# A change to a kernel

A Trainium2 kernel in Tile. Each change is traced through the code before it is run; then its result is given, and at the end why.

## The inputs

From the reference program:

~~~python
D_MODEL = 1024
BATCH = 1
SEQ = 512
DEPTH = 2
D_FF = 2816
GDN_HEADS = 8
GDN_DK = 128
GDN_DV = 128
CONV_K = 4
CHUNK = 64
MLA_HEADS = 8
Q_LORA = 384
KV_LORA = 256
QK_NOPE = 128
QK_ROPE = 64
V_HEAD = 128
ROPE_THETA = 10000.0
Q_BLOCK = 128
EPS = 1e-6
N_MOD = 9
GDN_QK = GDN_HEADS * GDN_DK
GDN_V = GDN_HEADS * GDN_DV
GDN_CONV_C = 2 * GDN_QK + GDN_V
MLA_QK = QK_NOPE + QK_ROPE
IN_SIZES = (GDN_CONV_C, GDN_V, GDN_HEADS, GDN_HEADS, Q_LORA, KV_LORA, QK_ROPE, D_MODEL, D_MODEL)
N_IN = GDN_CONV_C + GDN_V + 2 * GDN_HEADS + Q_LORA + KV_LORA + QK_ROPE + 2 * D_MODEL
kernel_name = 'hybrid_gdn_mla_macaron_adaln'
~~~

The reference program's inputs, by name, type and shape:

~~~text
x: float32 [1, 512, 1024]
c: float32 [1, 1024]
positions: int32 [1, 512]
ada_w: float32 [2, 1024, 9216]
ada_b: float32 [2, 9216]
norm_ffn1: float32 [2, 1024]
ffn1_w1: float32 [2, 1024, 2816]
ffn1_w3: float32 [2, 1024, 2816]
ffn1_w2: float32 [2, 2816, 1024]
norm_mix: float32 [2, 1024]
w_in: float32 [2, 1024, 6864]
gdn_conv: float32 [2, 4, 3072]
gdn_a_log: float32 [2, 8]
gdn_dt_bias: float32 [2, 8]
gdn_out_gain: float32 [2, 128]
mla_q_lat_gain: float32 [2, 384]
mla_kv_lat_gain: float32 [2, 256]
mla_w_q_up: float32 [2, 384, 1536]
mla_w_kv_up: float32 [2, 256, 2048]
mla_q_norm: float32 [2, 192]
mla_k_norm: float32 [2, 192]
w_branch_a: float32 [2, 1024, 1024]
w_branch_b: float32 [2, 1024, 1024]
w_out: float32 [2, 1024, 1024]
norm_ffn2: float32 [2, 1024]
ffn2_w1: float32 [2, 1024, 2816]
ffn2_w3: float32 [2, 1024, 2816]
ffn2_w2: float32 [2, 2816, 1024]
~~~

## The kernel

This version passes the check below. Parts that the changes do not touch are left out, as marked.

~~~python
import math
from contextlib import ExitStack
import concourse.bass as bass
import concourse.tile as tile
from concourse import mybir
from concourse._compat import with_exitstack
F32 = mybir.dt.float32
F32R = mybir.dt.float32r
I32 = mybir.dt.int32
AF = mybir.ActivationFunctionType
ALU = mybir.AluOpType
AX = mybir.AxisListType
P = 128
SEQ = 512
D = 1024
KT = D // P
NT = SEQ // P
DEPTH = 2
DFF = 2816
FT = DFF // P
THIRDS = ((0, 8), (8, 16), (16, 22))
HEADS = 8
NI = HEADS * NT
QL = 3
KL = 2
NOPE = 128
ROPE = 64
QK = NOPE + ROPE
PAIRS = HEADS // 2
EPS = 1e-6
NEG = -1e30
HALVES = ((0, 256), (256, 512))
FULL = ((0, 512),)
FILL_INVERT = (12, 12, 12, 12, 12, 12, 12, 8, 8, 8)
FILL_DELTA = ((0, 2, 2), (2, 2, 2), (2, 2, 2), (2, 2, 2))
FILL_ATTEND = (0, 0, 0, 0, 0, 5, 5, 5)
FILL_ATTEND_LAST = (2,) * 8
NORM_AT = (1, 3)
BEGIN = "kkkwwwwwwkwkkkk"
BEGIN_PE = (1, 2)
WQ, WK, WV, WZ, WLAT, WMISC, WGA, WGB = 0, 8, 16, 24, 32, 37, 38, 46
N_WIN = 54
V_NORM, V_ADAB, V_CONV, V_OG, V_QLG, V_KVG, V_QN, V_KN, V_ALOG, V_DTB, V_QPE, V_KPE = (
    0, 24, 96, 192, 193, 196, 198, 199, 200, 208, 216, 280)
N_VEC = 344
C_ID, C_NEG, C_NEGT, C_INVF = 0, 128, 256, 384
N_CONST = 416
BUFS = {
    "raw": 2, "wlo": 3, "whi": 3, "hhi": 1, "hlo": 1, "A": 2, "O": 8, "M": 1, "L": 5, "c3": 5, "cv": 3, "g": 7,
    "s1": 6, "vec": 2, "mod": 2, "nr": 4, "nv": 4, "sc4": 2, "ssq": 2, "sso": 2, "som": 2, "s2": 2, "mx": 4, "smx": 4,
    "ss": 2, "scl": 2, "rk": 2, "acc": 3, "sm": 2, "sc": 2, "po": 1,
}
ALIGN = {"hhi": 2048, "hlo": 2048, "A": 2048, "kph": 256, "c3": 256, "L": 512, "O": 256, "whi": 256, "wlo": 256}
class Trunk:
    def __init__(self, ctx, tc, aps):
        self.tc = tc
        self.nc = tc.nc
        self.ap = aps
        self.sb = ctx.enter_context(tc.tile_pool(name="sb", bufs=1))
        self.ps = ctx.enter_context(tc.tile_pool(name="ps", bufs=1, space=bass.MemoryType.PSUM))
        self.count = 0
        self.pin = False
        self.units, self.body, self.ahead = [], None, None
        self.queue = []
    def order(self, i):
        return self.tc.keep_in_program_order(i)
    def mm(self, *a, **k):
        i = self.nc.tensor.matmul(*a, **k)
        if self.pin:
            self.tc.keep_in_program_order(i)
    def tr(self, *a, **k):
        i = self.nc.tensor.transpose(*a, **k)
        if self.pin:
            self.tc.keep_in_program_order(i)
    def t(self, tag, shape, dt=F32):
        self.count += 1
        return self.sb.tile(list(shape), dt, tag=tag, name=f"{tag}_{self.count}", bufs=BUFS.get(tag, 1),
                            align_bytes=ALIGN.get(tag))
    def p(self, tag, shape=(P, SEQ)):
        self.count += 1
        return self.ps.tile(list(shape), F32, tag=tag, name=f"{tag}_{self.count}", bufs=BUFS[tag])
    def slab(self, src, n, place=None):
        nc = self.nc
        raw = self.t("raw", [P, 1024])
        hi, lo = place or (self.t("whi", [P, 1024], F32R), self.t("wlo", [P, 1024], F32R))
        nc.sync.dma_start(raw[:, :n], src)
        for a in range(0, n, 512):
            s = slice(a, min(a + 512, n))
            nc.scalar.copy(hi[:, s], raw[:, s])
            nc.vector.tensor_sub(lo[:, s], raw[:, s], hi[:, s].bitcast(F32))
        return hi, lo
    def mm3(self, out, w, x, start, stop):
        nc = self.nc
        self.mm(out, w[0], x[0], start=start, stop=False)
        self.mm(out, w[0], x[1], start=False, stop=False)
        self.mm(out, w[1], x[0], start=False, stop=stop)
    def split(self, hi, lo, src, scale=None):
        nc = self.nc
        if scale is None:
            nc.scalar.copy(hi, src)
            nc.vector.tensor_sub(lo, src, hi.bitcast(F32))
        else:
            nc.scalar.activation(hi, src, AF.Identity, scale=scale)
            nc.vector.scalar_tensor_tensor(lo, src, scale, hi.bitcast(F32), ALU.mult, ALU.subtract)
    def proj(self, out, w, acts, cols=(0, 512), ks=None):
        a, b = cols
        n = len(acts)
        for k in range(n) if ks is None else ks:
            xh, xl = acts[k]
            ws = slice(k * P, (k + 1) * P)
            self.mm3(out[:, a:b], (w[0][:, ws], w[1][:, ws]), (xh[:, a:b], xl[:, a:b]), k == 0, k == n - 1)
    def proj_steps(self, out, w, acts):
        for k in range(len(acts)):
            self.proj(out, w, acts, ks=(k,))
            yield
    def run_unit(self, unit):
        load, body = unit
        for _ in body(load()):
            pass
    def fill(self, n):
        for _ in range(n):
            while True:
                if self.body is None:
                    if not self.units:
                        return
                    load, body = self.units.pop(0)
                    self.body = body(self.ahead or load())
                    self.ahead = self.units[0][0]() if self.units else None
                if next(self.body, 0) != 0:
                    break
                self.body = None
    def fill_all(self):
        while self.units or self.body:
            self.fill(1)
    def hacts(self):
        return [(self.hhi[:, k, :], self.hlo[:, k, :]) for k in range(KT)]
    def setup(self):
        nc = self.nc
        self.one = self.t("ones", [P, 1])
        nc.vector.memset(self.one, 1.0)
        self.ones = self.one[:].to_broadcast([P, P])
        self.x = self.t("M", [P, KT, SEQ])
        self.condb = self.t("L", [P, D])
# ... lines 144 to 146 left out
        nc.sync.dma_start(ct, self.ap["c"])
        nc.sync.dma_start(self.condb, self.ap["crow"].to_broadcast([P, D]))
        self.cond = self.t("cond", [P, KT])
        self.const = self.t("const", [P, N_CONST])
        self.ident = self.const[:, C_ID:C_ID + P]
        self.neg = self.const[:, C_NEG:C_NEG + P]
        self.negt = self.const[:, C_NEGT:C_NEGT + P]
        nc.sync.dma_start(self.ident, self.ap["consts"][:, C_ID:C_ID + P])
        return ct
    def setup_late(self):
        nc = self.nc
        nc.sync.dma_start(self.const[:, P:], self.ap["consts"][:, P:])
        upper = self.t("s1", [P, P])
        nc.sync.dma_start(upper, self.ap["upper"])
        self.upper = self.t("upper", [P, P], F32R)
        nc.vector.tensor_copy(self.upper, upper)
    def rope_tables(self):
        nc = self.nc
        half = ROPE // 2
        n = NT * half
        pi_ = self.t("pos_i", [P, NT], I32)
# ... lines 168 to 195 left out
    def layer_vectors(self, l):
        nc = self.nc
        vec = self.t("vec", [P, N_VEC])
        nc.sync.dma_start(vec, self.ap["vec"][l])
        mod = self.t("mod", [P, 72])
        return vec, mod
    def ada_block(self, l, j, i, mod):
        raw = self.t("L", [P, D])
        self.nc.sync.dma_start(raw, self.ap["ada_w"][l, j, i])
        o = j * KT + i
        self.order(self.nc.vector.scalar_tensor_tensor(raw, raw, 1.0, self.condb, ALU.mult, ALU.mult,
                                                       accum_out=mod[:, o:o + 1]))
    def ada_block_pe(self, i, out):
        raw = self.t("L", [P, KT, P])
        self.nc.sync.dma_start(raw, self.ap["ada_s"][i])
        for k in range(KT):
            self.mm(out, raw[:, k, :], self.cond[:, k:k + 1], start=k == 0, stop=k == KT - 1)
    def ada_chunk(self, l, j, vec, mod):
        def step(i):
            self.ada_block(l, j, i, mod)
            if i == KT - 1:
                o = j * KT
                self.nc.vector.tensor_add(mod[:, o:o + KT], mod[:, o:o + KT], vec[:, V_ADAB + o:V_ADAB + o + KT])
        return [lambda i=i: step(i) for i in range(KT)]
    def tick(self, n=1):
        for _ in range(n):
            if self.queue:
                self.queue.pop(0)()
    def drain(self):
        while self.queue:
            self.queue.pop(0)()
    def set_gain(self, j, vec, mod):
        gain = self.t(f"gain{j}", [P, KT])
        o = (3 * j + 1) * KT
        self.nc.vector.scalar_tensor_tensor(gain, mod[:, o:o + KT], 1.0,
                                            vec[:, V_NORM + j * KT:V_NORM + (j + 1) * KT], ALU.add, ALU.mult)
        return gain
    def set_gate(self, j, mod):
        gate = self.t(f"gate{j}", [P, KT])
        self.nc.vector.tensor_scalar(gate, mod[:, (3 * j + 2) * KT:(3 * j + 3) * KT], 0.5, 0.5, ALU.mult, ALU.add)
        return gate
    def norm_square(self, k, cols):
        nc = self.nc
        a, b = cols
        if k == 0:
            if a == 0:
                self.ss = self.t("g", [P, SEQ])
            nc.scalar.activation(self.ss[:, a:b], self.x[:, k, a:b], AF.Square)
        else:
            sq = self.t("g", [P, SEQ])
            nc.scalar.activation(sq[:, a:b], self.x[:, k, a:b], AF.Square)
            nc.vector.tensor_add(self.ss[:, a:b], self.ss[:, a:b], sq[:, a:b])
    def rsqrt(self, out, a, table=True):
        nc = self.nc
        n = out.shape[-1]
        if table:
            nc.scalar.activation(out, a, AF.Sqrt)
            nc.vector.reciprocal(out, out)
        else:
            nc.vector.tensor_scalar(out.bitcast(I32), a.bitcast(I32), -0.5, float(0x5F3759DF), ALU.mult, ALU.add)
        t = self.t("nr", [P, NI])[:, :n]
        for _ in range(1 if table else 3):
            nc.vector.scalar_tensor_tensor(t, out, -0.5, out, ALU.mult, ALU.mult)
            nc.vector.tensor_mul(t, t, a)
            nc.vector.scalar_tensor_tensor(out, t, 1.5, out, ALU.add, ALU.mult)
    def norm_scale(self, cols):
        nc = self.nc
        a, b = cols
        n = (b - a) // P
        ps = self.p("sm", [P, n, P])
        for i in range(n):
            self.mm(ps[:, i, 0:1], self.ss[:, a + i * P:a + (i + 1) * P], self.one, start=True, stop=True)
        var, rn = self.t("nv", [P, NT])[:, :n], self.t("nv", [P, NT])[:, :n]
        nc.vector.tensor_scalar(var, ps[:, :, 0], 1.0 / D, EPS, ALU.mult, ALU.add)
        self.rsqrt(rn, var, True)
        yield
        rb = self.p("po", [P, n, P])
        for i in range(n):
            self.mm(rb[:, i, :], rn[:, i:i + 1].to_broadcast([P, P]), self.ident, start=True, stop=True)
        yield rb[:].rearrange("p t c -> p (t c)")
    def norm(self, j, gain, mod, cols):
        scale = self.norm_scale(cols)
        for _ in range(2):
            self.pin = cols[0] == 0
            rb = next(scale)
            self.pin = False
            if rb is None:
                yield
        self.norm_apply(j, gain, mod, cols, rb)
    def norm_apply(self, j, gain, mod, cols, rb):
        nc = self.nc
        a, b = cols
        if a == 0:
            self.hhi = self.t("hhi", [P, KT, SEQ], F32R)
            self.hlo = self.t("hlo", [P, KT, SEQ], F32R)
        for k in range(KT):
            h = self.t("g", [P, SEQ])
            sh = mod[:, 3 * j * KT + k:3 * j * KT + k + 1]
            hi, lo = self.hhi[:, k, a:b], self.hlo[:, k, a:b]
            nc.vector.scalar_tensor_tensor(h[:, a:b], self.x[:, k, a:b], gain[:, k:k + 1], rb, ALU.mult, ALU.mult)
            nc.scalar.activation(hi, h[:, a:b], AF.Identity, bias=sh)
            if k % 4 == 1:
                nc.scalar.activation(h[:, a:b], h[:, a:b], AF.Identity, bias=sh)
                nc.gpsimd.tensor_sub(lo, h[:, a:b], hi.bitcast(F32))
            else:
                nc.vector.scalar_tensor_tensor(lo, h[:, a:b], sh, hi.bitcast(F32), ALU.add, ALU.subtract)
    def residual(self, m, ps, gate, cols):
        a, b = cols
        self.nc.vector.scalar_tensor_tensor(self.x[:, m, a:b], ps[:, a:b], gate[:, m:m + 1], self.x[:, m, a:b],
                                            ALU.mult, ALU.add)
    def close(self, get, acts, gate, finish, spare=(), ahead=None):
        late = KT - len(spare)
        for m in range(late):
# ... lines 309 to 311 left out
            self.residual(m, ps, gate, FULL[0])
            if finish is not None:
                finish(m, FULL[0])
            self.tick()
        ws = [get(m, place) for m, place in zip(range(late, KT), spare)]
        if ahead is not None:
            ahead()
        self.tick(len(ws))
        norms = []
        for (a, b), tag in zip(HALVES if ws else (), ("acc", "sc")):
            for m, s in zip(range(late, KT), ws):
# ... lines 323 to 325 left out
                norm = finish(m, (a, b))
                if norms and m - late in NORM_AT:
                    next(norms[0], None)
                if norm is not None:
                    norms.append(norm)
        for norm in norms:
            for _ in norm:
                pass
    def ffn_early(self, l, w):
        return [self.slab(self.ap[f"{w}_{n}"][l, m].rearrange("p k c -> p (k c)"), 1024)
                for n, m in (("w1", 0), ("w3", 0), ("w1", 1))]
    def ffn(self, l, w, gate, finish, early, ahead=None):
# ... lines 338 to 341 left out
        def up_slab(src, m):
            return self.slab(src[l, m].rearrange("p k c -> p (k c)"), 1024)
        def glu(m, ps1, ps3):
# ... lines 345 to 353 left out
            else:
                o = self.t("O", [P, 2, SEQ], F32R)
                hi, lo = o[:, 0, :], o[:, 1, :]
            self.split(hi, lo, s)
            g[m] = (hi, lo)
        def up(m):
            s1 = up_slab(w1, m)
            s3 = up_slab(w3, m)
            ps1, ps3 = self.p("acc"), self.p("sc")
            self.proj(ps1, s1, acts)
            self.proj(ps3, s3, acts)
            glu(m, ps1, ps3)
            if m > 2:
                self.tick(2)
# ... lines 368 to 380 left out
        def first_begun():
            n = len(early) // 2
            s = up_slab(w3, n)
            for m in range(n):
                glu(m, early[2 * m], early[2 * m + 1])
            ps = self.p("sc")
            self.proj(ps, s, acts)
            glu(n, early[2 * n], ps)
            return n + 1
        def down(i):
            k0, k1 = THIRDS[i]
            xs = [g[k] for k in range(k0, k1)]
            get = lambda m, place=None: self.slab(w2[l, m, :, k0:k1, :].rearrange("p k c -> p (k c)"), (k1 - k0) * P,
                                                  place)
            spare = []
            if i == 2:
                for _ in range(2):
                    sp = self.t("A", [P, 4, 1024], F32R)
                    spare += [(sp[:, 0], sp[:, 1]), (sp[:, 2], sp[:, 3])]
            self.close(get, xs, gate, finish if i == 2 else None, spare, ahead if i == 2 else None)
# ... lines 401 to 409 left out
    def conv(self, ps, vec, tile_index, out):
        nc = self.nc
        w = [vec[:, V_CONV + 4 * tile_index + j:V_CONV + 4 * tile_index + j + 1] for j in range(4)]
        acc = self.t("cv", [P, SEQ])
        nc.scalar.activation(acc, ps, AF.Identity, scale=w[3])
        for j in range(3):
            s = 3 - j
            nc.vector.scalar_tensor_tensor(acc[:, s:], ps[:, :SEQ - s], w[j], acc[:, s:], ALU.mult, ALU.add)
        th = self.t("cv", [P, SEQ])
        nc.scalar.activation(th, acc, AF.Tanh, scale=0.5)
        nc.vector.scalar_tensor_tensor(out, th, 1.0, acc, ALU.add, ALU.mult)
    def token_major(self, src):
        ps = self.p("sm", [P, NT, P])
        for c in range(NT):
            self.tr(ps[:, c, :], src[:, c * P:(c + 1) * P], self.ident)
        return ps
    def sum_squares(self, src, out):
        nc = self.nc
        sq = self.t("g", [P, NT, P])
        nc.scalar.activation(sq, src, AF.Square)
        nc.vector.tensor_reduce(out, sq, axis=AX.X, op=ALU.add)
    def win(self, l, m):
        return self.slab(self.ap["w_in"][l, m].rearrange("p k c -> p (k c)"), 1024)
    def gates(self, misc, vec):
# ... lines 434 to 441 left out
        nc.scalar.activation(S3(th), hc(ROPE), AF.Tanh, scale=0.5)
# ... lines 443 to 472 left out
        G = t("G")
# ... lines 474 to 480 left out
    def cum_rows(self, gt, h):
        ps = self.p("sm", [P, NT, P])
        for c in range(NT):
            i = h * NT + c
            for part in ("ghi", "glo"):
                self.mm(ps[:, c, :], gt[part][:, i:i + 1].to_broadcast([P, P]), self.upper,
                                      start=part == "ghi", stop=part == "glo")
        return ps
    def decay(self, gt, h, rows):
        nc = self.nc
        hs = slice(h * NT, (h + 1) * NT)
        e = self.t("g", [P, NT, P])
        nc.vector.tensor_sub(e, rows, gt["G"][:, hs].unsqueeze(2).to_broadcast([P, NT, P]))
        nc.gpsimd.tensor_add(e, e, self.neg.unsqueeze(1).to_broadcast([P, NT, P]))
        nc.scalar.activation(e, e, AF.Exp)
        nc.gpsimd.tensor_mul(e, e, gt["kap"][:, hs].unsqueeze(2).to_broadcast([P, NT, P]))
        return e
# ... lines 498 to 512 left out
    def invert(self, mall, tt):
        nc = self.nc
        B = 32
# ... lines 516 to 540 left out
        QUADS = [(slice(16 * i, 16 * i + 16), 16 * i, slice(a * B, (a + 1) * B), slice((a + 1) * B, (a + 2) * B), i, a)
# ... lines 542 to 563 left out
        for ns, n0, sa, sb_, i, a in reversed(QUADS):
            ps2 = self.p(tags[i], [P, 16, B])
            for n in range(16):
                self.mm(ps2[sa, n, :], pq[sb_, n0 + n, :], yd[sb_, n0 + n, :], start=True, stop=True)
            nc.scalar.activation(tt[sa, ns, sb_], ps2[sa], AF.Copy, scale=-1.0)
        yield
        p2 = [self.t("O", [P, 16, 64]) for _ in range(2)]
        for i in range(2):
            for q in range(2):
                ps = self.p(tags[q], [P, 8, 64])
                for n in range(8):
                    m = 16 * i + 8 * q + n
                    self.mm(ps[64:, n, :], mall[0:64, m, 64:], x64[i][0:64, 8 * q + n, :],
                                     start=True, stop=True)
                nc.vector.tensor_copy(p2[i][64:, 8 * q:8 * q + 8, :], ps[64:])
        yield
        for i in range(2):
            for q in range(2):
                ps2 = self.p(tags[q], [P, 8, 64])
                m0 = 16 * i + 8 * q
                for n in range(8):
                    self.mm(ps2[0:64, n, :], p2[i][64:, 8 * q + n, :], tt[64:, m0 + n, 64:],
                                     start=True, stop=True)
                nc.scalar.activation(tt[0:64, m0:m0 + 8, 64:], ps2[0:64], AF.Copy, scale=-1.0)
    def gdn_units(self, l, h, vec, st):
        nc = self.nc
        acts = self.hacts()
        def qv(i, w):
            if i == 0:
                st["qv"] = self.t("O", [P, 2, SEQ])
            ps = self.p("acc")
            yield from self.proj_steps(ps, w, acts)
            self.conv(ps, vec, (h, 16 + h)[i], st["qv"][:, i, :])
        def z(w):
            ps = self.p("acc")
            yield from self.proj_steps(ps, w, acts)
            zt = self.t("cv", [P, SEQ])
            nc.scalar.activation(zt, ps, AF.Tanh, scale=0.5)
            st["z2"] = self.t("c3", [P, SEQ])
            nc.vector.scalar_tensor_tensor(st["z2"], zt, 1.0, ps, ALU.add, ALU.mult)
        load = lambda m: lambda: self.win(l, m + h)
        return [(load(WQ), lambda w: qv(0, w)), (load(WV), lambda w: qv(1, w)), (load(WZ), z)]
    def gdn_prep(self, l, h, gt, kT, st):
        nc = self.nc
        hs = slice(h * NT, (h + 1) * NT)
        bc = lambda col: col[:, hs].unsqueeze(2).to_broadcast([P, NT, P])
        qT, vT = st["qv"][:, 0, :], st["qv"][:, 1, :]
        e = self.t("g", [P, NT, P])
        nc.sync.dma_start(e, self.ap["spill_e"][l, h])
        kv = self.t("L", [P, 2, NT, P])
        kd, vn = kv[:, 0], kv[:, 1]
        yield
        nc.vector.tensor_mul(vn, self.token_major(vT), bc(gt["nh"]))
        nc.vector.tensor_mul(kd, self.token_major(kT), bc(gt["kd"]))
        yield
        kq = self.p("sm", [P, NT, P])
        for c in range(NT):
            cs = slice(c * P, (c + 1) * P)
            self.mm(kq[:, c, :], kT[:, cs], qT[:, cs], start=True, stop=True)
        nc.vector.tensor_mul(e, kq, e)
        st["ssq"] = self.t("ssq", [P, NT])
        self.sum_squares(self.token_major(qT), st["ssq"])
        st.update(qT=qT, e=e, kd=kd, vn=vn, osb=self.t("g", [P, NT, P]), state=None)
    def gdn_chunk(self, h, c, gt, kT, tt, st):
        nc = self.nc
        i = h * NT + c
        cs = slice(c * P, (c + 1) * P)
        state = st["state"]
        if c:
            ks = self.p("sc", [P, P])
            self.mm(ks, kT[:, cs], state, start=True, stop=True)
            r = self.t("s1", [P, P])
            nc.vector.scalar_tensor_tensor(r, ks, gt["eG"][:, i:i + 1], st["vn"][:, c, :], ALU.mult, ALU.subtract)
            yield
        else:
            yield
            r = st["vn"][:, 0, :]
        vp = self.p("sc", [P, P])
        self.mm(vp, tt[:, i, :], r, start=True, stop=True)
        v = self.t("s1", [P, P])
        nc.vector.tensor_scalar(v, vp, -1.0 if c else 1.0, None, ALU.mult)
        yield
        if c < NT - 1:
            sp = self.p("sc", [P, P])
            self.mm(sp, st["kd"][:, c, :], v, start=True, stop=True)
            new = self.t("s1", [P, P])
            if c:
# ... lines 651 to 656 left out
        if c:
            self.mm(op[:, 0, :], st["qT"][:, cs], state, start=True, stop=True)
        self.mm(op[:, 1, :], st["e"][:, c, :], v, start=True, stop=True)
        if c:
            nc.scalar.activation(o, op[:, 0, :], AF.Copy, scale=gt["eG"][:, i:i + 1])
            nc.vector.tensor_add(o, o, op[:, 1, :])
        else:
            nc.scalar.copy(o, op[:, 1, :])
        if c == 0:
            st["sso"] = self.t("sso", [P, NT])
        nc.scalar.activation(op[:, 0, :], o, AF.Square, accum_out=st["sso"][:, c:c + 1])
        yield
    def gdn_tail(self, st):
        nc = self.nc
# ... lines 671 to 673 left out
        nc.vector.scalar_tensor_tensor(a, a, 1.0 / P, ssq, ALU.mult, ALU.add)
        self.rsqrt(m[:], a[:])
        nc.vector.tensor_mul(osb, osb, m[:].unsqueeze(2).to_broadcast([P, NT, P]))
        yield
        ot = self.p("po")
        for c in range(NT):
            self.tr(ot[:, c * P:(c + 1) * P], osb[:, c, :], self.ident)
        nc.vector.scalar_tensor_tensor(z2, ot, self.ogh, z2, ALU.mult, ALU.mult)
        o = self.t("O", [P, 2, SEQ], F32R)
        self.split(o[:, 0, :], o[:, 1, :], z2)
        st["o"] = (o[:, 0, :], o[:, 1, :])
    def latent_units(self, l, vec, ms, out):
        nc = self.nc
        acts = self.hacts()
        keep = {}
        def unit(i, w):
            ps = self.p("acc")
            yield from self.proj_steps(ps, w, acts)
            s2 = self.t("cv", [P, SEQ])
            nc.scalar.activation(s2, ps, AF.Square)
            if i in (0, QL):
                keep["sq"] = s2
            else:
                nc.vector.tensor_add(keep["sq"], keep["sq"], s2)
            la = self.t("L", [P, 2, SEQ], F32R)
            gcol = V_QLG + i
            self.split(la[:, 0, :], la[:, 1, :], ps, vec[:, gcol:gcol + 1])
            out.append((la[:, 0, :], la[:, 1, :]))
            if i in (QL - 1, QL + KL - 1):
                s = self.p("sm", [P, NT, P])
                for c in range(NT):
                    self.mm(s[:, c, :], keep["sq"][:, c * P:(c + 1) * P], self.ones, start=True, stop=True)
                which = 0 if i < QL else 1
                n = (QL, KL)[which] * P
                nc.vector.tensor_scalar(ms[:, which, :], s[:, :, 0], 1.0 / n, EPS, ALU.mult, ALU.add)
        return [(lambda i=i: self.win(l, WLAT + i), lambda w, i=i: unit(i, w)) for i in range(QL + KL)]
    def rope(self, out, x, a, b, heads):
        nc = self.nc
        half = ROPE // 2
        ab = lambda t, lo, n: t[:, lo:lo + n].unsqueeze(1).to_broadcast([P, heads, n])
        sw, xa = self.t("s1", [P, heads, ROPE]), self.t("s1", [P, heads, ROPE])
        nc.gpsimd.tensor_mul(xa, x, ab(a, 0, ROPE))
        nc.gpsimd.tensor_mul(sw[:, :, 0:half], x[:, :, half:ROPE], ab(b, 0, half))
        nc.gpsimd.tensor_mul(sw[:, :, half:ROPE], x[:, :, 0:half], ab(b, half, half))
        for i in range(2):
            nc.gpsimd.tensor_add(out[:, :, i], xa, sw)
    def rope_gains(self, vec, col, tag):
        nc = self.nc
        half = ROPE // 2
        ab = self.t(tag, [P, 2, NT, ROPE])
        a, b = ab[:, 0], ab[:, 1]
        g1 = vec[:, col:col + half].unsqueeze(1).to_broadcast([P, NT, half])
        g2 = vec[:, col + half:col + ROPE].unsqueeze(1).to_broadcast([P, NT, half])
        nc.gpsimd.tensor_mul(a[:, :, 0:half], self.cos, g1)
        nc.gpsimd.tensor_mul(a[:, :, half:], self.cos, g2)
        nc.gpsimd.tensor_mul(b[:, :, 0:half], self.sin, g2)
        nc.gpsimd.tensor_scalar(b[:, :, 0:half], b[:, :, 0:half], -1.0, None, ALU.mult)
        nc.gpsimd.tensor_mul(b[:, :, half:], self.sin, g1)
        return a, b
    def mla_keys_pe(self, misc, vec):
        nc = self.nc
        ka, kb = self.rope_gains(vec, V_KPE, "g")
        kr = self.t("kr", [P, NT, ROPE])
        sspe = self.t("sspe", [P, NT])
        sq = self.t("g", [P, NT, ROPE])
        nc.scalar.activation(sq, misc[:, :, 0:ROPE], AF.Square)
        nc.vector.tensor_reduce(sspe, sq, axis=AX.X, op=ALU.add)
        half = ROPE // 2
        sw = self.t("g", [P, NT, ROPE])
        nc.gpsimd.tensor_mul(kr, misc[:, :, 0:ROPE], ka)
        nc.gpsimd.tensor_mul(sw[:, :, 0:half], misc[:, :, half:ROPE], kb[:, :, 0:half])
        nc.gpsimd.tensor_mul(sw[:, :, half:], misc[:, :, 0:half], kb[:, :, half:])
        nc.gpsimd.tensor_add(kr, kr, sw)
        return kr, sspe
    def mla_make(self, l, pr, lat, mla, st):
        nc = self.nc
        ql, kl = lat[:QL], lat[QL:]
        A = self.t("A", [P, KT, SEQ])
        two = lambda tag: (lambda t: [t[:, i] for i in range(2)])(self.t(tag, [P, 2, SEQ], F32R))
        one = lambda: [self.t("c3", [P, SEQ], F32R)[:] for _ in range(2)]
        qp, kph, kpl = (two("O"), two("O"), two("O")) if pr % 2 else (one(), two("kph"), one())
        V = A[:, 4:6, :].rearrange("p a b -> p (a b)").rearrange("p (t c) -> p t c", t=NT)
        kraw = A[:, 6:8, :].rearrange("p a b -> p (a b)").rearrange("p (t h d) -> p t h d", t=NT, h=2)
        wq_ap, wkv_ap = self.ap["w_q_up"], self.ap["w_kv_up"]
        wqs = [self.slab(wq_ap[l, pr, :, 0:2, :].rearrange("p k c -> p (k c)"), 4 * QK),
               self.slab(wq_ap[l, pr, :, 2:3, :].rearrange("p k c -> p (k c)"), 2 * QK)]
        wkv = self.slab(wkv_ap[l, pr].rearrange("p k c -> p (k c)"), 1024)
        ss = self.t("ss", [P, 2, NT, 2])
        def query_tail(t, qtm, qr):
            ts_ = slice(t * P, (t + 1) * P)
            tp = self.p("sm", [P, 4, P])
            for i in range(2):
                self.tr(tp[:, i, :], qtm[:, i, 0:NOPE], self.ident)
            for i in range(2):
                self.tr(tp[:, 2 + i, :], qr[:, i].rearrange("p a d -> p (a d)"), self.ident)
            nc.scalar.activation(A[:, 0:2, ts_], tp[:, 0:2, :], AF.Identity, scale=mla["gqk"])
            for i in range(2):
                nc.scalar.copy(qp[i][:, ts_], tp[:, 2 + i, :])
                nc.vector.tensor_sub(qp[i][ROPE:, ts_], tp[ROPE:, 2 + i, :], qp[i][ROPE:, ts_].bitcast(F32))
        tail = None
        for t in range(NT):
            ts_ = slice(t * P, (t + 1) * P)
            ps = self.p("acc", [P, 2, QK])
            p2 = ps[:].rearrange("p h d -> p (h d)")
            for k in range(QL):
                whi, wlo = wqs[k // 2]
                cs = slice((k % 2) * 2 * QK, (k % 2 + 1) * 2 * QK)
                self.mm3(p2, (ql[k][0][:, ts_], ql[k][1][:, ts_]), (whi[:, cs], wlo[:, cs]), k == 0, k == QL - 1)
            qtm = self.t("cv", [P, 2, QK])
            nc.scalar.copy(qtm, ps)
            nc.scalar.activation(ps, ps, AF.Square)
            nc.vector.tensor_reduce(ss[:, 0, t, :], ps, axis=AX.X, op=ALU.add)
            qr = self.t("s2", [P, 2, 2, ROPE])
            self.rope(qr, qtm[:, :, NOPE:QK], mla["qa"][:, t, :], mla["qb"][:, t, :], 2)
            if tail is not None:
                query_tail(*tail)
            tail = (t, qtm, qr)
            pk = self.p("acc")
            for k in range(KL):
                cs = slice(k * 512, (k + 1) * 512)
                self.mm3(pk, (kl[k][0][:, ts_], kl[k][1][:, ts_]), (wkv[0][:, cs], wkv[1][:, cs]), k == 0, k == KL - 1)
            kn = pk[:, 0:256].rearrange("p (h d) -> p h d", h=2)
            nc.vector.tensor_scalar(V[:, t, :], pk[:, 256:512], mla["rkv"][:, t:t + 1], None, ALU.mult)
            nc.scalar.copy(kraw[:, t], kn)
            nc.scalar.activation(kn, kn, AF.Square)
            nc.vector.tensor_reduce(ss[:, 1, t, :], kn, axis=AX.X, op=ALU.add)
            yield
        query_tail(*tail)
        b2 = lambda col: col.unsqueeze(2).to_broadcast([P, NT, 2])
        nc.vector.tensor_scalar(ss[:, 0], ss[:, 0], 1.0 / QK, None, ALU.mult)
        nc.vector.tensor_add(ss[:, 0], ss[:, 0], b2(mla["qms"][:]))
        nc.vector.tensor_mul(ss[:, 1], ss[:, 1], b2(mla["rkv2"][:]))
        nc.vector.tensor_add(ss[:, 1], ss[:, 1], b2(mla["kpe"][:]))
        scl = self.t("scl", [P, 2, NT, 2])
        self.rsqrt(scl[:].rearrange("p a t h -> p (a t h)"), ss[:].rearrange("p a t h -> p (a t h)"))
        nc.vector.tensor_scalar(scl[:, 0], scl[:, 0], QK ** -0.5, None, ALU.mult)
        rk = self.t("rk", [P, NT, 2])
        nc.vector.tensor_mul(rk, scl[:, 1], b2(mla["rkv"][:]))
        for t in range(NT):
            ts_ = slice(t * P, (t + 1) * P)
            kr = kraw[:, t]
            nc.vector.tensor_mul(kr, kr, rk[:, t, :].unsqueeze(2).to_broadcast([P, 2, P]))
            kp = self.t("s2", [P, 2, 2, ROPE])
            for i in range(2):
                nc.vector.tensor_scalar(kp[:, i], mla["kr"][:, t, :].unsqueeze(1).to_broadcast([P, 2, ROPE]),
                                        scl[:, 1, t, i:i + 1], None, ALU.mult)
            tp = self.p("sm", [P, 4, P])
            for i in range(2):
                self.tr(tp[:, i, :], kr[:, i, :], self.ident)
            for i in range(2):
                self.tr(tp[:, 2 + i, :], kp[:, i].rearrange("p a d -> p (a d)"), self.ident)
            nc.vector.tensor_copy(A[:, 2:4, ts_], tp[:, 0:2, :])
            for i in range(2):
                self.split(kph[i][:, ts_], kpl[i][:, ts_], tp[:, 2 + i, :])
        st.update(A=A, V=V, scl=scl, qp=qp, kph=kph, kpl=kpl)
    def attend(self, st, hh, i, out_tag, outs):
        nc = self.nc
        A, V, scl = st["A"], st["V"], st["scl"]
        n = (i + 1) * P
        qs = slice(i * P, n)
        ps = self.p("sc")
        self.mm(ps[:, :n], A[:, hh, qs], A[:, 2 + hh, :n], start=True, stop=False)
        self.mm(ps[:, :n], st["qp"][hh][:, qs], st["kph"][hh][:, :n], start=False, stop=False)
        self.mm(ps[:, :n], st["qp"][hh][:, qs], st["kpl"][hh][:, :n], start=False, stop=True)
        nc.vector.tensor_add(ps[:, qs], ps[:, qs], self.negt)
        mx = self.t("mx", [P, 1])
        nc.vector.tensor_reduce(mx, ps[:, :n], axis=AX.X, op=ALU.max)
        sc = scl[:, 0, i, hh:hh + 1]
        nc.vector.tensor_scalar(mx, mx, sc, -1.0, ALU.mult, ALU.mult)
        pr = self.t("g", [P, SEQ])
        sm = self.t("smx", [P, 1])
        nc.scalar.activation(pr[:, :n], ps[:, :n], AF.Exp, bias=mx, scale=sc, accum_out=sm)
        nc.vector.reciprocal(sm, sm)
        nc.vector.tensor_scalar(pr[:, :n], pr[:, :n], sm, None, ALU.mult)
        yield
        pt = self.p("sm")
        for k in range(i + 1):
            ks = slice(k * P, (k + 1) * P)
            self.tr(pt[:, ks], pr[:, ks], self.ident)
        pT = self.t("g", [P, SEQ])
        nc.scalar.copy(pT[:, :n], pt[:, :n])
        yield
        if i == 0:
            st["po"] = self.p("po")
        po = st["po"]
        for k in range(i + 1):
            self.mm(po[:, qs], V[:, k, hh * P:(hh + 1) * P], pT[:, k * P:(k + 1) * P],
                             start=k == 0, stop=k == i)
        if i == NT - 1:
            o = self.t(out_tag, [P, 2, SEQ], F32R)
            self.split(o[:, 0, :], o[:, 1, :], po)
            outs.append((o[:, 0, :], o[:, 1, :]))
    def mix_early(self, l):
        return [self.win(l, WMISC), self.win(l, WK), self.win(l, WK + 1)]
    def mix(self, l, vec, gate, finish, ws, ahead):
# ... lines 869 to 880 left out
        mT = self.t("cv", [P, SEQ])
        nc.scalar.copy(mT, pp[0])
        misc = self.t("g", [P, NT, ROPE + 2 * HEADS])
        nc.vector.tensor_copy(misc, self.token_major(mT)[:, :, 0:ROPE + 2 * HEADS])
        gt = self.gates(misc, vec)
        for n in ("ssk", "kap", "kd", "nh"):
# ... lines 887 to 897 left out
        hu = [self.gdn_units(l, h, vec, heads[h]) for h in range(HEADS)]
        ms = self.t("ms", [P, 2, NT])
        lat = []
        lat_units = self.latent_units(l, vec, ms, lat)
        units = [lat_units[0], lat_units[1], hu[0][2], hu[1][2], hu[0][0], hu[0][1], hu[1][0], hu[1][1], lat_units[2],
                 hu[2][2], hu[2][0], hu[2][1]]
        for h in (HEADS - 2, HEADS - 1):
            self.run_unit(units.pop(0))
            self.key_system(l, gt, h, kT[h], mall)
        kr, sspe = self.mla_keys_pe(misc, vec)
        nc.vector.tensor_mul(gt["kd"], gt["kap"], gt["dl"])
        nh = gt["nh"]
        nc.vector.tensor_scalar(nh, gt["ssk"], 0.25, EPS, ALU.mult, ALU.add)
        rs = self.t("s1", [P, NI])
        self.rsqrt(rs[:], nh[:])
        nc.vector.tensor_mul(nh, nh, rs)
        self.ogh = self.t("ogh", [P, 1])
        nc.vector.tensor_scalar(self.ogh, vec[:, V_OG:V_OG + 1], 0.5, None, ALU.mult)
        tt = self.t("A", [P, NI, P])
        self.units = units + [u for h in range(3, HEADS) for u in hu[h]]
        for i, _ in enumerate(self.invert(mall, tt)):
            self.fill(FILL_INVERT[i])
        t1 = []
        def ga_unit(m, w):
            if m == 0:
                t1.append(self.t("M", [P, KT, SEQ]))
            ps = self.p("acc")
            yield from self.proj_steps(ps, w, acts)
            nc.scalar.activation(t1[0][:, m, :], ps, AF.Tanh, scale=0.5)
        gas = [(lambda m=m: self.win(l, WGA + m), lambda w, m=m: ga_unit(m, w)) for m in range(KT)]
        self.units += gas + lat_units[3:]
        for _ in self.gdn_prep(l, 0, gt, kT[0], heads[0]):
            pass
        tail = iter(())
        for h in range(HEADS):
            prep = self.gdn_prep(l, h + 1, gt, kT[h + 1], heads[h + 1]) if h + 1 < HEADS else iter(())
            for c in range(NT):
                for i, _ in enumerate(self.gdn_chunk(h, c, gt, kT[h], tt, heads[h])):
                    if c == 1 and i == 2:
                        next(tail, None)
                    if c > 0 and i == 0:
                        next(prep, None)
                    self.fill(FILL_DELTA[c][i])
            tail = self.gdn_tail(heads[h])
            next(tail)
        self.fill(2)
        next(tail, None)
        self.fill_all()
        ga = [st["o"] for st in heads]
        qa, qb = self.rope_gains(vec, V_QPE, "c3")
        rkv, rkv2, kpe, qms, gqk = (self.t(n, [P, w]) for n, w in
                                    (("rkv", NT), ("rkv2", NT), ("kpe", NT), ("qms", NT), ("gqk", 1)))
        self.rsqrt(rkv[:], ms[:, 1, :])
        nc.vector.tensor_mul(rkv2, rkv, rkv)
        nc.vector.tensor_scalar(rkv2, rkv2, 1.0 / QK, None, ALU.mult)
        nc.vector.tensor_scalar(kpe, sspe, 1.0 / QK, EPS, ALU.mult, ALU.add)
        nc.vector.tensor_scalar(qms, ms[:, 0, :], EPS, None, ALU.mult)
        nc.vector.tensor_mul(gqk, vec[:, V_QN:V_QN + 1], vec[:, V_KN:V_KN + 1])
        mla = dict(rkv=rkv, rkv2=rkv2, kpe=kpe, qms=qms, gqk=gqk, kr=kr, qa=qa, qb=qb)
        def a_unit(m, w):
            ps = self.p("acc")
            yield from self.proj_steps(ps, w, ga)
            nc.vector.scalar_tensor_tensor(t1[0][:, m, :], t1[0][:, m, :], 1.0, ps, ALU.add, ALU.mult)
        later = [(lambda m=m: self.slab(self.ap["w_branch_a"][l, m].rearrange("p k c -> p (k c)"), 1024),
                  lambda w, m=m: a_unit(m, w)) for m in range(KT)]
        def gb_unit(m, w):
            ps = self.p("acc")
            yield from self.proj_steps(ps, w, acts)
            gate_b = self.t("g", [P, SEQ])
            nc.scalar.activation(gate_b, ps, AF.Tanh, scale=0.5)
            nc.scalar.dma_start(self.ap["spill_b"][l, m], gate_b)
        gbs = [(lambda m=m: self.win(l, WGB + m), lambda w, m=m: gb_unit(m, w)) for m in range(KT)]
        pairs = [{} for _ in range(PAIRS)]
        ob = []
        for _ in self.mla_make(l, 0, lat, mla, pairs[0]):
            pass
        for u in later:
            self.run_unit(u)
        wait = []
        for pr in range(PAIRS):
            last = pr + 1 == PAIRS
            make = iter(()) if last else self.mla_make(l, pr + 1, lat, mla, pairs[pr + 1])
            for step in range(2 * NT):
                cur = self.attend(pairs[pr], step // NT, step % NT, "O" if pr < 2 else "L", ob)
                next(cur)
                wait.append(cur)
                if step < 5:
                    next(make, None)
                elif step == 5 and not last:
                    self.units += gbs[2 * pr:2 * pr + 2]
                if last and step == 0:
                    self.units += gbs[6:]
                if len(wait) > 1:
                    next(wait[-2])
                if len(wait) > 2:
                    self.fill((FILL_ATTEND_LAST if last else FILL_ATTEND)[step])
                    next(wait.pop(0), None)
            if not last:
                self.fill_all()
        next(wait[-1])
        self.fill_all()
        for cur in wait:
            next(cur, None)
        yh = self.t("A", [P, KT, SEQ], F32R)
        yl = self.t("A", [P, KT, SEQ], F32R)
        for m in range(KT):
            w = self.slab(self.ap["w_branch_b"][l, m].rearrange("p k c -> p (k c)"), 1024)
            gate_b = self.t("c3", [P, SEQ])
            nc.sync.dma_start(gate_b, self.ap["spill_b"][l, m])
            ps = self.p("acc")
            self.proj(ps, w, ob)
            y = self.t("g", [P, SEQ])
            nc.vector.scalar_tensor_tensor(y, gate_b, 1.0, ps, ALU.add, ALU.mult)
            nc.gpsimd.tensor_add(y, y, t1[0][:, m, :])
            self.split(yh[:, m, :], yl[:, m, :], y)
        ys = [(yh[:, k, :], yl[:, k, :]) for k in range(KT)]
        self.x = self.t("M", [P, KT, SEQ])
# ... lines 1015 to 1019 left out
    def begin(self, ct, vec, mod):
        nc, ordered = self.nc, self.order
        w1, w3 = self.ap["ffn1_w1"], self.ap["ffn1_w3"]
        self.pin = True
        ss = self.t("g", [P, SEQ])
        for k in range(KT):
            sq = self.t("g", [P, SEQ]) if k else ss
            ordered(nc.scalar.activation(sq, self.x[:, k, :], AF.Square))
            if k:
                ordered(nc.vector.tensor_add(ss, ss, sq))
        ps = self.p("sm", [P, NT, P])
        for i in range(NT):
            self.mm(ps[:, i, 0:1], ss[:, i * P:(i + 1) * P], self.one, start=True, stop=True)
        ordered(nc.scalar.activation(self.cond, ct, AF.Silu))
        ordered(nc.scalar.activation(self.condb, self.condb, AF.Silu))
        nc.scalar.dma_start(self.ap["spill_c"], self.condb)
        var, rn, t = (self.t(n, [P, NT]) for n in ("nv", "nv", "nr"))
        ordered(nc.vector.tensor_scalar(var, ps[:, :, 0], 1.0 / D, EPS, ALU.mult, ALU.add))
        ordered(nc.scalar.activation(rn, var, AF.Sqrt))
        ordered(nc.vector.reciprocal(rn, rn))
        ordered(nc.vector.scalar_tensor_tensor(t, rn, -0.5, rn, ALU.mult, ALU.mult))
        ordered(nc.vector.tensor_mul(t, t, var))
        ordered(nc.vector.scalar_tensor_tensor(rn, t, 1.5, rn, ALU.add, ALU.mult))
        rp = self.p("po", [P, NT, P])
        for i in range(NT):
            self.mm(rp[:, i, :], rn[:, i:i + 1].to_broadcast([P, P]), self.ident, start=True, stop=True)
        rb = self.t("c3", [P, SEQ])
        ordered(nc.scalar.copy(rb, rp[:].rearrange("p t c -> p (t c)")))
        shp = self.p("po", [P, KT])
        self.hhi = self.t("hhi", [P, KT, SEQ], F32R)
# ... lines 1050 to 1059 left out
        def low():
            if late:
                k, h, sh = late.pop()
                ordered(nc.vector.scalar_tensor_tensor(acts[k][1], h, sh, acts[k][0].bitcast(F32), ALU.add,
                                                       ALU.subtract))
                ks.append(k)
                for s, p in zip(slabs, prods):
                    self.proj(p, s, acts, ks=(k,))
        k = 0
        for what in BEGIN:
            if what == "w":
# ... lines 1071 to 1075 left out
                for a in (0, 512):
                    s = slice(a, a + 512)
                    ordered(nc.scalar.copy(hi[:, s], raw[:, s]))
                    ordered(nc.vector.tensor_sub(lo[:, s], raw[:, s], hi[:, s].bitcast(F32)))
                slabs.append((hi, lo))
# ... lines 1081 to 1099 left out
        low()
        self.pin = False
        return prods
    def run(self, out):
# ... lines 1104 to 1108 left out
        nxt = {}
        def then(make, *a):
            def ahead():
                nxt["w"] = make(*a)
            return ahead
        for l in range(DEPTH):
            state = {}
            def done(j, v, md):
                def finish(m, cols):
                    self.norm_square(m, cols)
                    if m < KT - 1:
                        return None
                    if cols[0] == 0:
                        state[j] = self.set_gain(j, v, md)
                    return self.norm(j, state[j], md, cols)
                return finish
# ... lines 1125 to 1143 left out
                def emit(m, cols):
                    a, b = cols
                    nc.sync.dma_start(out[:, m, a:b], self.x[:, m, a:b])
                self.ffn(l, "ffn2", _Lazy(lambda: self.set_gate(2, mod)), emit, nxt["w"])
class _Lazy:
    def __init__(self, make):
        self.make = make
        self.tile = None
    def __getitem__(self, key):
        if self.tile is None:
            self.tile = self.make()
        return self.tile[key]
@with_exitstack
def trunk_kernel(ctx: ExitStack, tc: tile.TileContext, aps: dict, out: bass.AP):
    Trunk(ctx, tc, aps).run(out)
def layout(inp):
    import numpy as np
    f = {k: np.asarray(v) for k, v in inp.items()}
    L = DEPTH
    A = np.ascontiguousarray
    f32 = np.float32
    def mtiles(w):
        K, M = w.shape[1:]
        return A(w.reshape(L, K // P, P, M // P, P).transpose(0, 3, 2, 1, 4))
    def cols(v):
        return v.reshape(L, -1, P).transpose(0, 2, 1)
    def rows(v):
        return np.broadcast_to(v[:, None, :], (L, P, v.shape[1]))
# ... lines 1172 to 1207 left out
def kernel(**inputs):
# ... lines 1209 to 1212 left out
    for name, a in layout(inputs).items():
        arrays[f"in_{name}"] = a
        aps[name] = nc.dram_tensor(f"in_{name}", a.shape, mybir.dt.from_np(a.dtype), kind="ExternalInput").ap()
    aps["spill_e"] = nc.dram_tensor("spill_e", (DEPTH, HEADS, P, NT, P), F32, kind="Internal").ap()
    aps["spill_b"] = nc.dram_tensor("spill_b", (DEPTH, KT, P, SEQ), F32, kind="Internal").ap()
    aps["spill_c"] = nc.dram_tensor("spill_c", (P, D), F32, kind="Internal").ap()
    aps["spill"] = nc.dram_tensor("spill", (P, KT, SEQ), F32, kind="Internal").ap()
    out = nc.dram_tensor("out_xT", (P, KT, SEQ), F32, kind="ExternalOutput").ap()
# ... lines 1221 to 1226 left out
~~~

## The check

Each version is built for the chip and then run in the instruction-level simulator with its race detector on. The run must end, and the outputs must be finite and agree with the reference within bounds. A version can fail by a data race, a semaphore race, a deadlock, NaN or inf, wrong values, a read of memory that it has not written, or a refusal by the build. The simulator fills memory that was never written with NaN and refuses most reads of bytes that still belong to an earlier tile. Tile gives a tile its slot at its first write; tiles of one tag take their slots in the order in which the code first writes them, while other ready work may be reordered; a deadlock over slots is found when the kernel is built. The race detector takes semaphore waits and drains, with what follows from them, as order. Queue order serves between TensorE's matmuls and transposes, except in the row-tile case below; on another engine it does not order a compute instruction's write after an earlier compute instruction's read, whatever the distance. It also counts as data races, when nothing orders them, two engines on one PSUM bank and 32-partition quadrant, reads included; two matmuls from different row tiles of one tiling mode into one bank and quadrant; and two Pool instructions in which different Q7 cores both read or both write the same 16 partitions, the cores being counted from each operand's start partition. A wait on an engine's compute instruction covers its earlier compute instructions. Most reads of SBUF or PSUM bytes last written under another tensor's name are refused, padding included.

## Change 1, to the kernel above

~~~diff
--- before.py
+++ after.py
@@ -31,10 +31,12 @@
 NEG = -1e30
 HALVES = ((0, 256), (256, 512))
 FULL = ((0, 512),)
+SIDES = ((slice(0, ROPE), slice(ROPE, P)), (slice(ROPE, P), slice(0, ROPE)))
 FILL_INVERT = (12, 12, 12, 12, 12, 12, 12, 8, 8, 8)
 FILL_DELTA = ((0, 2, 2), (2, 2, 2), (2, 2, 2), (2, 2, 2))
-FILL_ATTEND = (0, 0, 0, 0, 0, 5, 5, 5)
+FILL_ATTEND = (0, 0, 0, 0, 4, 4, 4, 4)
 FILL_ATTEND_LAST = (2,) * 8
+FILL_MAKE = (0, 0, 0, 4, 20, 8)
 NORM_AT = (1, 3)
 BEGIN = "kkkwwwwwwkwkkkk"
 BEGIN_PE = (1, 2)
@@ -267,7 +269,7 @@
             self.mm(ps[:, i, 0:1], self.ss[:, a + i * P:a + (i + 1) * P], self.one, start=True, stop=True)
         var, rn = self.t("nv", [P, NT])[:, :n], self.t("nv", [P, NT])[:, :n]
         nc.vector.tensor_scalar(var, ps[:, :, 0], 1.0 / D, EPS, ALU.mult, ALU.add)
-        self.rsqrt(rn, var, True)
+        self.rsqrt(rn, var, False)
         yield
         rb = self.p("po", [P, n, P])
         for i in range(n):
@@ -715,8 +717,7 @@
         nc.gpsimd.tensor_mul(xa, x, ab(a, 0, ROPE))
         nc.gpsimd.tensor_mul(sw[:, :, 0:half], x[:, :, half:ROPE], ab(b, 0, half))
         nc.gpsimd.tensor_mul(sw[:, :, half:ROPE], x[:, :, 0:half], ab(b, half, half))
-        for i in range(2):
-            nc.gpsimd.tensor_add(out[:, :, i], xa, sw)
+        nc.gpsimd.tensor_add(out, xa, sw)
     def rope_gains(self, vec, col, tag):
         nc = self.nc
         half = ROPE // 2
@@ -764,12 +765,11 @@
             tp = self.p("sm", [P, 4, P])
             for i in range(2):
                 self.tr(tp[:, i, :], qtm[:, i, 0:NOPE], self.ident)
-            for i in range(2):
-                self.tr(tp[:, 2 + i, :], qr[:, i].rearrange("p a d -> p (a d)"), self.ident)
+            self.tr(tp[:, 2, :], qr[:].rearrange("p a d -> p (a d)"), self.ident)
             nc.scalar.activation(A[:, 0:2, ts_], tp[:, 0:2, :], AF.Identity, scale=mla["gqk"])
-            for i in range(2):
-                nc.scalar.copy(qp[i][:, ts_], tp[:, 2 + i, :])
-                nc.vector.tensor_sub(qp[i][ROPE:, ts_], tp[ROPE:, 2 + i, :], qp[i][ROPE:, ts_].bitcast(F32))
+            for i, (own, other) in enumerate(SIDES):
+                nc.scalar.copy(qp[i][own, ts_], tp[own, 2, :])
+                nc.vector.tensor_sub(qp[i][other, ts_], tp[own, 2, :], qp[i][own, ts_].bitcast(F32))
         tail = None
         for t in range(NT):
             ts_ = slice(t * P, (t + 1) * P)
@@ -783,7 +783,7 @@
             nc.scalar.copy(qtm, ps)
             nc.scalar.activation(ps, ps, AF.Square)
             nc.vector.tensor_reduce(ss[:, 0, t, :], ps, axis=AX.X, op=ALU.add)
-            qr = self.t("s2", [P, 2, 2, ROPE])
+            qr = self.t("s2", [P, 2, ROPE])
             self.rope(qr, qtm[:, :, NOPE:QK], mla["qa"][:, t, :], mla["qb"][:, t, :], 2)
             if tail is not None:
                 query_tail(*tail)
@@ -805,26 +805,30 @@
         nc.vector.tensor_mul(ss[:, 1], ss[:, 1], b2(mla["rkv2"][:]))
         nc.vector.tensor_add(ss[:, 1], ss[:, 1], b2(mla["kpe"][:]))
         scl = self.t("scl", [P, 2, NT, 2])
-        self.rsqrt(scl[:].rearrange("p a t h -> p (a t h)"), ss[:].rearrange("p a t h -> p (a t h)"))
+        self.rsqrt(scl[:].rearrange("p a t h -> p (a t h)"), ss[:].rearrange("p a t h -> p (a t h)"), False)
         nc.vector.tensor_scalar(scl[:, 0], scl[:, 0], QK ** -0.5, None, ALU.mult)
         rk = self.t("rk", [P, NT, 2])
         nc.vector.tensor_mul(rk, scl[:, 1], b2(mla["rkv"][:]))
+        yield
         for t in range(NT):
             ts_ = slice(t * P, (t + 1) * P)
             kr = kraw[:, t]
             nc.vector.tensor_mul(kr, kr, rk[:, t, :].unsqueeze(2).to_broadcast([P, 2, P]))
-            kp = self.t("s2", [P, 2, 2, ROPE])
+            kp = self.t("s2", [P, 2, ROPE])
             for i in range(2):
-                nc.vector.tensor_scalar(kp[:, i], mla["kr"][:, t, :].unsqueeze(1).to_broadcast([P, 2, ROPE]),
-                                        scl[:, 1, t, i:i + 1], None, ALU.mult)
+                nc.vector.tensor_scalar(kp[:, i], mla["kr"][:, t, :], scl[:, 1, t, i:i + 1], None, ALU.mult)
             tp = self.p("sm", [P, 4, P])
             for i in range(2):
                 self.tr(tp[:, i, :], kr[:, i, :], self.ident)
-            for i in range(2):
-                self.tr(tp[:, 2 + i, :], kp[:, i].rearrange("p a d -> p (a d)"), self.ident)
+            self.tr(tp[:, 2, :], kp[:].rearrange("p a d -> p (a d)"), self.ident)
             nc.vector.tensor_copy(A[:, 2:4, ts_], tp[:, 0:2, :])
-            for i in range(2):
-                self.split(kph[i][:, ts_], kpl[i][:, ts_], tp[:, 2 + i, :])
+            for i, (own, _) in enumerate(SIDES):
+                self.split(kph[i][own, ts_], kpl[i][own, ts_], tp[own, 2, :])
+            if t == 1:
+                yield
+        for i, (own, other) in enumerate(SIDES):
+            nc.scalar.copy(kph[i][other], kph[i][own].bitcast(F32))
+            nc.vector.tensor_copy(kpl[i][other], kpl[i][own].bitcast(F32))
         st.update(A=A, V=V, scl=scl, qp=qp, kph=kph, kpl=kpl)
     def attend(self, st, hh, i, out_tag, outs):
         nc = self.nc
@@ -947,7 +951,7 @@
         qa, qb = self.rope_gains(vec, V_QPE, "c3")
         rkv, rkv2, kpe, qms, gqk = (self.t(n, [P, w]) for n, w in
                                     (("rkv", NT), ("rkv2", NT), ("kpe", NT), ("qms", NT), ("gqk", 1)))
-        self.rsqrt(rkv[:], ms[:, 1, :])
+        self.rsqrt(rkv[:], ms[:, 1, :], False)
         nc.vector.tensor_mul(rkv2, rkv, rkv)
         nc.vector.tensor_scalar(rkv2, rkv2, 1.0 / QK, None, ALU.mult)
         nc.vector.tensor_scalar(kpe, sspe, 1.0 / QK, EPS, ALU.mult, ALU.add)
@@ -969,10 +973,10 @@
         gbs = [(lambda m=m: self.win(l, WGB + m), lambda w, m=m: gb_unit(m, w)) for m in range(KT)]
         pairs = [{} for _ in range(PAIRS)]
         ob = []
-        for _ in self.mla_make(l, 0, lat, mla, pairs[0]):
-            pass
-        for u in later:
-            self.run_unit(u)
+        self.units += later
+        for i, _ in enumerate(self.mla_make(l, 0, lat, mla, pairs[0])):
+            self.fill(FILL_MAKE[i])
+        self.fill_all()
         wait = []
         for pr in range(PAIRS):
             last = pr + 1 == PAIRS
@@ -981,9 +985,8 @@
                 cur = self.attend(pairs[pr], step // NT, step % NT, "O" if pr < 2 else "L", ob)
                 next(cur)
                 wait.append(cur)
-                if step < 5:
-                    next(make, None)
-                elif step == 5 and not last:
+                next(make, None)
+                if step == 4 and not last:
                     self.units += gbs[2 * pr:2 * pr + 2]
                 if last and step == 0:
                     self.units += gbs[6:]
~~~

### Trace

1. Hunks in order.
- `SIDES`, `FILL_ATTEND`, `FILL_MAKE`: partition halves 0:64 and 64:128, and fill counts.
- `norm_scale`: `rsqrt` with `table=False` on "nv" and "nr" tiles.
- `rope`: one GpSimd add into `out`.
- `query_tail`: one transpose into `tp[:, 2, :]` ("sm"); copy and subtract per half into `qp[i]`.
- `qr`, `kp`: "s2" tiles shrink to [P, 2, 64].
- `scl`: `table=False`; two new yields in `mla_make`.
- Key loop: split per half, then cross-half copies of `kph`, `kpl`.
- `rkv`: `table=False`.
- `mix`: `later` is interleaved with `mla_make` of pair 0.
- Attend loop: `next(make, None)` every step; `gbs` queued at step 4.

2. Yield counts. `mla_make` yields 4 times in the first loop, once after `rk` and once at `t == 1`: 6, equal to `len(FILL_MAKE)`. For pairs 1 to 3, steps 0 to 5 take the six yields and step 6 runs to `st.update`, so `pairs[pr + 1]` is filled before the next pair's step 0. The sum of `FILL_MAKE` is 32 steps, half of the 64 in `later`; `fill_all` runs the rest.

3. `rsqrt` without the table. `out.bitcast(I32) = a.bitcast(I32) * -0.5 + 0x5F3759DF` is computed in fp32. For a = 1.0 the bits are 1.065e9 and the result is 1.597e9 - 0.533e9 = 1.065e9, near 0.97. fp32 rounding at 2^30 costs up to about 128 in the low bits, which is negligible against the 3.5% seed error. Three Newton rounds give 0.035, 1.8e-3, 5e-6, then rounding level. All arguments are positive through `EPS` or `qms`. Widths are 2, 4 and 16, within the 32 columns of "nr". `out` and `a` are distinct SBUF tiles, and `out` is written first. No printed call used this branch before, and the operands are 4-byte and aligned. The values hold.

4. Query layout. `qr` is [token, 128] with head 0 in columns 0:64 and head 1 in 64:128, so `tp[:, 2, :]` has head 0 on partitions 0:64 and head 1 on 64:128. For i = 0, `qp[0][0:64]` is hi and `qp[0][64:128]` is lo. For i = 1, `qp[1][64:128]` is hi and `qp[1][0:64]` is lo. All 128 partitions of each column block are written before `attend` reads them. In `tensor_sub`, `tp[own]` and `qp[i][own]` start on the same partition and only one input is in SBUF. The output starts at 0 or 64, both quadrant starts. The unwritten `tp[:, 3, :]` is no longer read.

5. PSUM readers of `tp`. ScalarE reads `tp[:, 0:2, :]` and `tp[own, 2, :]`, VectorE reads `tp[own, 2, :]`, all in one bank of one tile. Tile's bank tracking serializes two engines on one bank inside a tensor, and each subtract also waits for its copy through `qp[i][own]`. The key loop has the same pairing through `split`.

6. Key layout. `split` writes `kph[i][own, ts_]` and `kpl[i][own, ts_]` for t = 0 to 3, all 512 columns. The closing copies duplicate them to `other`. `attend` then sums (hi + lo) of the query against `kph` and `kpl`, the same sum as before. Each copy has one input and disjoint partitions for source and destination. Do 64 partitions move from 0 to 64 legally? The Trainium skill, "DVE: scalar operands, raw-bit mode, write accounting and state across instructions", counts channels from an instruction's start partition; for a ScalarE copy with different input and output starts the Trainium skill does not say. This remains a build risk, not a shown fault.

7. Slots of "whi" and "wlo" (3 each) in pair 0. `mla_make` first loads `wqs[0]`, `wqs[1]` and `wkv`, filling all three slots. Their last readers are the matmuls of t = 3. The fills after yields 0 to 2 are 0, so the first `load()` comes at yield 3, behind those matmuls. It takes two slabs (unit and `ahead`), whose slots are freed by instructions earlier in the code. "acc" (3): `ps` and `pk` of t = 3 are released by their reduces. "O" is only read by `a_unit`; pair 0 uses "c3" and "kph". No cycle arises here.

8. The same slots in the attend loop. `gbs` are queued at step 4, after the last t = 3 matmuls at step 3. The fill at step 4 comes after `next(make)`, and 4 + 4 + 4 + 4 = 16 covers two units of 8. The slabs of the next `mla_make` follow `fill_all`. Closed by order of code.

9. Tag "O" (8) at pair 1's make, run during pr = 0. `ga` held 8 tiles, all released by the `later` units that `fill_all` finished. `qp`, `kph`, `kpl` take 3 and pair 0's outputs 2. During pr = 2, pair 3's make needs 3 with 4 outputs of pairs 0 and 1 live: 7, plus pair 1's three. Pair 1's `qp`, `kph`, `kpl` are last read in the first stage of `attend` at pr = 1 step 7, earlier in the code. The first write to `kph` moves from step 4 to step 5; the peak does not grow.

10. Tag "c3" (5). `qa`/`qb` hold 1, pair 0 takes `qp` twice and `kpl` twice: 5. Pair 2's make runs in pr = 1, after pair 0's score matmuls. `z2` tiles were released in `gdn_tail`. "kph" has one slot, first written for pair 2 at pr = 1 step 5, after pair 0's last read.

11. Tags "s2", "sm", "scl", "rk", "A". At step 4, `query_tail(*tail)` frees the last `qr`; `kp` tiles follow in steps 5 and 6 and are read by their transposes at once. Each `tp` is written and read within one segment, with no yield between, so "sm" (2) interleaves with `pt` without a cycle. `scl` of pair pr + 1 needs the slot of pair pr - 1, last read at that pair's step 7. `rk` lives across yields with 2 slots. "A" of pair pr + 1 is first written at step 0, and needs pair pr - 1's slot while two of its `attend` stages are still written later in the code, at steps 0 and 1. Those stages read `V` and do not depend on the make; this position is untouched by the diff, since step 0 called `next(make)` already.

12. GpSimd. The single `tensor_add(out, xa, sw)` covers partitions 0:128 in every operand, so each core keeps its own 16 partitions. Removing the second add drops no wait, because Tile orders the transpose after the writer of `qr`.

13. Space. "s2" shrinks and no tag grows. `key_system`, `gates` and `first` are left out and are not touched.

14. Forecast. No certain fault was found: values, coverage and slot order all close. The residual risks are a build refusal of the cross-half copies or of the int32 `tensor_scalar`, then a slot cycle. The riskiest new access is `attend` reading `kph[i][other]` and `kpl[i][other]`; it is closed by `nc.scalar.copy(kph[i][other], ...)` and `tensor_copy(kpl[i][other], ...)`, which write all 512 columns before `st.update`. The version is expected to pass.

Verdict before the run: it passes the check (chance of passing: 72 in 100).

### Result

The version passed the check.

## Why change 1 passed

A near version deadlocked:

~~~text
DeadlockException: Deadlock detected!
Tile gqk_3235_18696 (needed by I-18712, InstTensorTensor from kernel.py::959) is waiting for a slot of tag 'gqk' of pool 'sb' (bufs=1); all of that tag's slots are held by gqk_1144_6482.
Tile M_1692_9153 (needed by I-9154, InstDMACopy from kernel.py::1019) is waiting for a slot of tag 'M' of pool 'sb' (bufs=1); all of that tag's slots are held by M_964_5722.
Tile whi_1169_6561 (needed by I-6564, InstTensorCopy from kernel.py::91) is waiting for a slot of tag 'whi' of pool 'sb' (bufs=3); all of that tag's slots are held by whi_1153_6506, whi_1156_6514, whi_1159_6520.
[cut]
~~~

From that version to this one:

~~~diff
--- before.py
+++ after.py
@@ -37,5 +37,5 @@
 FILL_ATTEND = (0, 0, 0, 0, 4, 4, 4, 4)
 FILL_ATTEND_LAST = (2,) * 8
-FILL_MAKE = (4, 8, 8, 12, 16, 16)
+FILL_MAKE = (0, 0, 0, 4, 20, 8)
 NORM_AT = (1, 3)
 BEGIN = "kkkwwwwwwkwkkkk"
~~~

The tightest place is interleaving `later` with pair 0's `mla_make`. "whi" has 3 slots. `wqs[0]`, `wqs[1]` and `wkv` take all three and are read by matmuls up to t = 3. `FILL_MAKE = (0, 0, 0, 4, 20, 8)` issues no `load()` until the fourth yield, behind those matmuls in the code.

The deciding rule is the check's: tiles of one tag are first written in code order. The slot count comes from `BUFS`.

The near version has `FILL_MAKE[0] = 4`, so an `a_unit` slab is requested after t = 0. In the message, `whi_1169` waits on `whi_1153`, `whi_1156` and `whi_1159`. Counting `self.count` from `gqk_1144` gives these as the three `mla_make` slabs and the first `w_branch_a` slab.

The other edge is not in the printed part of the message. It is likely "acc": `a_unit`'s `ps = self.p("acc")` is first written in the code before the `ps` and `pk` of t = 1. Its matmul needs the waiting slab, while the slot frees only after t = 3. The "gqk" and "M" waits likely follow from this.

The kernel before the change ran `later` after all of `mla_make`. In the attend loop, `step == 4` and the zeros of `FILL_ATTEND` at steps 0 to 3 give `gbs` the same protection; filling them earlier is not run.

The trace in hindsight. Step 7 decided it: three slabs fill "whi", and the zero fills keep the first `load()` behind t = 3. It did not name the "acc" write order that likely closes the cycle. Step 14 ranked `kph[i][other]` riskiest, but the near run failed on step 7's slots.

Step 11 miscounts: "two of its `attend` stages are still written later". Three remain (step 6's last, step 7's second and last), and two of them read `V`. That point also closed partly on "untouched by the diff".

The result settles that the build accepts the cross-half copies and the int32 `tensor_scalar`, and that the simulated values agree. Their behaviour on a chip is not run. Steps 9 and 10 counted "O" and "c3" from the printed lines alone; what the left-out lines of `mix` and `gdn_tail` hold in those tags was not seen.

To carry over. When a change interleaves a second stream of tile loads into a generator, count the tag's slots held across each yield. Check that the first interleaved load stands in the code after the last reader of a held slot, especially where both streams also share another tag whose tiles are first written in code order.
